# A change to a kernel

A Trainium2 kernel in raw Bass for eight cores. Each change is traced through the code before it is run; then its result is given, and at the end why.

## The inputs

From the reference program:

~~~python
D_MODEL = 1024
BATCH = 1
SEQ = 1024
DEPTH = 1
CHUNK = 64
EPS = 1e-6
A_WIDTH = 512
CONV_WIDTH_A = 3
N_HEADS = 8
N_KV_HEADS = 2
HEAD_DIM = 64
WINDOW = 128
WINDOW_CHUNKS = WINDOW // CHUNK
SGU_LEN = 128
SGU_GROUPS = 4
SGU_WIDTH = 512
SGU_GROUP_DIM = SGU_WIDTH // SGU_GROUPS
N_BRANCH = 3
BRANCH_WIDTH = 512
D_FF = 2816
CONV_WIDTH_F = 3
SPLIT_SIZES = (A_WIDTH, A_WIDTH, A_WIDTH,
               N_HEADS * HEAD_DIM, N_KV_HEADS * HEAD_DIM, N_KV_HEADS * HEAD_DIM,
               SGU_WIDTH, SGU_WIDTH,
               N_BRANCH * D_MODEL)
D_IN = sum(SPLIT_SIZES)
SPLIT_POINTS = [int(c) for c in np.cumsum(SPLIT_SIZES)[:-1]]
kernel_name = 'hybrid_gated_conv_swa_sgu_convffn'
_drawn_inputs = setup_inputs
def setup_inputs(seed: int = 0) -> dict:
    key = jax.random.key(seed)
    ks = jax.random.split(key, 17)
    f32 = jnp.float32
    nrm = lambda k, shape, scale: jax.random.normal(k, shape, f32) * scale
    return {
        'x': nrm(ks[0], (BATCH, SEQ, D_MODEL), 1.0),
        'mix_norm_g': 1.0 + nrm(ks[1], (DEPTH, D_MODEL), 0.02),
        'w_in': nrm(ks[2], (DEPTH, D_MODEL, D_IN), D_MODEL ** -0.5),
        'b_in': nrm(ks[3], (DEPTH, D_IN), 0.02),
        'conv_a_w': nrm(ks[4], (DEPTH, CONV_WIDTH_A, A_WIDTH), CONV_WIDTH_A ** -0.5),
        'q_norm_g': 1.0 + nrm(ks[5], (DEPTH, HEAD_DIM), 0.02),
        'k_norm_g': 1.0 + nrm(ks[6], (DEPTH, HEAD_DIM), 0.02),
        'attn_sink': nrm(ks[7], (DEPTH, N_HEADS), 0.5),
        'sgu_norm_g': 1.0 + nrm(ks[8], (DEPTH, SGU_WIDTH), 0.02),
        'sgu_w': nrm(ks[9], (DEPTH, SGU_GROUPS, SGU_LEN, SGU_LEN), SGU_LEN ** -0.5),
        'sgu_b': 1.0 + nrm(ks[10], (DEPTH, SGU_GROUPS, SGU_LEN), 0.02),
        'w_branch': nrm(ks[11], (DEPTH, N_BRANCH, BRANCH_WIDTH, D_MODEL), BRANCH_WIDTH ** -0.5),
        'w_out': nrm(ks[12], (DEPTH, D_MODEL, D_MODEL), D_MODEL ** -0.5),
        'ffn_norm_g': 1.0 + nrm(ks[13], (DEPTH, D_MODEL), 0.02),
        'w_up': nrm(ks[14], (DEPTH, D_MODEL, 2 * D_FF), D_MODEL ** -0.5),
        'conv_f_w': nrm(ks[15], (DEPTH, CONV_WIDTH_F, 2 * D_FF), CONV_WIDTH_F ** -0.5),
        'w_down': nrm(ks[16], (DEPTH, D_FF, D_MODEL), D_FF ** -0.5),
    }
def setup_inputs(seed=0):
    import zlib
    import numpy as np
    out = dict(_drawn_inputs(seed))
    spreads = {}
    factors = {'q_norm_g': 8.0,
     'k_norm_g': 8.0,
     'attn_sink': 8.0,
     'sgu_norm_g': 8.0,
     'sgu_b': 8.0,
     'ffn_norm_g': 4.257}
    for name, (base, spread) in spreads.items():
        noise = np.random.default_rng([zlib.crc32(name.encode()), seed]).standard_normal(out[name].shape)
        drawn = base * np.exp(spread * noise) if base else spread * noise
        out[name] = __import__('jax').numpy.asarray(drawn.astype(out[name].dtype))
    for name, factor in factors.items():
        out[name] = (out[name] * factor).astype(out[name].dtype)
    return out
~~~

## The kernel

This version passes the check below. Parts that the changes do not touch are left out, as marked.

~~~python
from contextlib import ExitStack
import concourse.bass as bass
from concourse import mybir
F32 = mybir.dt.float32
F32R = mybir.dt.float32r
ALU = mybir.AluOpType
ACT = mybir.ActivationFunctionType
AX_X = mybir.AxisListType.X
CORES = 8
P = 128
SEQ = 1024
D = 1024
KD = D // P
BR = 512
KB = BR // P
OWN = SEQ // CORES
FRAME = 2 * OWN
HALO = 2
W = HALO + OWN
WA = 2 * HALO + OWN
T2 = FRAME - W
HD = 64
CHUNK = 64
SG = 4
SVV = BR + P
FF_TILES = 22
EPS = 1e-6
TILES = 10
BLOCK = KD * P
RING = 8
SPLIT = 3
EARLY_DOWN = (9, 11, 13)
C_MIX, C_FFN, C_BIAS = 0, 8, 16
N_BIAS = 45
C_CONVF = C_BIAS + N_BIAS
C_CONVA = C_CONVF + 2 * FF_TILES * 3
C_QG = C_CONVA + KB * 3
C_KG, C_SGU, C_SINK, C_MASK = C_QG + 1, C_QG + 2, C_QG + 6, C_QG + 16
C_HEADS = C_QG + 17
C_IDENT = C_HEADS + P
N_CONST = C_IDENT + P
Z_K, Z_Q, Z_U, Z_A, Z_GA, Z_GC, Z_GB, Z_OUT, Z_UP = 0, 1, 5, 9, 21, 37, 53, 69, 77
Z_END = Z_UP + 2 * FF_TILES
BIAS_OF = {Z_K: 0, Z_Q: 1, Z_U: 5, Z_GC: 9, Z_A: 17, Z_GA: 29, Z_GB: 37}
ACT_READS = list(range(Z_U, Z_A)) + list(range(Z_A, Z_GA, 3)) + list(range(Z_GA, Z_OUT, 2))
DVE_READS = [z for z in range(Z_END) if z not in ACT_READS]
DOWN_UNITS = FF_TILES // 2
SVV_UNITS = 3
STREAM = [("kq", i) for i in range(3)] + [("u", i) for i in range(2)] + [("a", i) for i in range(6)]
STREAM += [("svv", i) for i in range(SVV_UNITS)]
for _stage in ("ga", "gc", "gb"):
    STREAM += [(_stage, i) for i in range(KD)]
STREAM += [("out", i) for i in range(KD // 2)]
for _r in range(FF_TILES):
    STREAM += [("up", _r)]
    if _r in EARLY_DOWN:
        STREAM += [("down", EARLY_DOWN.index(_r))]
STREAM += [("down", i) for i in range(SPLIT, DOWN_UNITS)]
POOL_SPLITS = [0] + [SVV_UNITS + i for i in range(SPLIT)]
UNIT = {name: n for n, name in enumerate(STREAM)}
def unit_of(z):
    for z0, stage in ((Z_UP, "up"), (Z_OUT, "out"), (Z_GB, "gb"), (Z_GC, "gc"), (Z_GA, "ga"), (Z_A, "a"), (Z_U, "u"),
                      (Z_K, "kq")):
        if z >= z0:
            return UNIT[stage, (z - z0) // 2], (z - z0) % 2 * BLOCK
LAST_Z = {unit_of(z)[0]: z for z in range(Z_END)}
class Count:
    def __init__(self):
        self.n = 0
    def up(self):
        self.n += 1
        return self.n
def hybrid_layer(nc, x, w_kq, w_svv, w_u, w_gc, w_a, w_ga, w_gb, w_out, w_up, w_down, const, rows, sgu_wt,
                 alibi, out):
    with ExitStack() as ctx:
        def sb(name, shape, dt=F32):
            return ctx.enter_context(nc.sbuf_tensor(name, shape, dt))
        def sem(name):
            return ctx.enter_context(nc.semaphore(name))
        ring = sb("ring", [P, RING, 2 * BLOCK])
        split_hi = sb("split_hi", [P, SPLIT * 2 * BLOCK], F32R)
        split_lo = sb("split_lo", [P, SPLIT * 2 * BLOCK], F32R)
        const_sb = sb("const_sb", [P, N_CONST])
        rows_sb = sb("rows_sb", [P, SVV + SG * W])
        sgu_wt_sb = sb("sgu_wt_sb", [P, SG, P])
        ones = sb("ones", [P, P])
        eps = sb("eps", [P, 1])
        power = sb("power", [P, 1])
        xt = sb("xt", [P, KD, FRAME])
        rms_x = sb("rms_x", [P, FRAME])
        rs_x = sb("rs_x", [P, FRAME])
        h = sb("h", [P, KD, FRAME])
        k_own = sb("k_own", [P, 2, FRAME])
        q_main = sb("q_main", [P, 2, 4, CHUNK])
        q_halo = sb("q_halo", [P, P])
# ... lines 96 to 110 left out
        x1 = sb("x1", [P, KD, W])
# ... lines 112 to 115 left out
        h_hi = parts_hi[:, 0:KD * FRAME].rearrange("p (k t) -> p k t", k=KD)
        h_lo = parts_lo[:, 0:KD * FRAME].rearrange("p (k t) -> p k t", k=KD)
        act_hi = parts_hi[:, :].rearrange("p (k t) -> p k t", k=FF_TILES)
        act_lo = parts_lo[:, :].rearrange("p (k t) -> p k t", k=FF_TILES)
        probs = sb("probs", [P, TILES * P])
        x1_sq = h[:, :, 0:W]
        xg = ring[:, RING - 1, :].rearrange("p (k t) -> p k t", k=KD)
        a_c, a_ch = (t[:, :, :].rearrange("p k t -> p (k t)")[:, 0:KB * WA].rearrange("p (j t) -> p j t", j=KB)
                     for t in (merged, x1))
        scratch = sb("scratch", [P, 4 * FRAME + 4 * 4 * W])
        place = [0]
        def short(n):
            place[0] += n
            assert place[0] <= scratch.shape[1]
            return scratch[:, place[0] - n:place[0]]
        x_sq = short(KD * FRAME).rearrange("p (k t) -> p k t", k=KD)
        place[0] = 0
        k_raw, k_sq, rms_k, rs_k = (short(FRAME) for _ in range(4))
        q_raw, q_sq, rms_q, rs_q = (short(4 * W) for _ in range(4))
# ... lines 135 to 143 left out
        psum = ctx.enter_context(nc.psum_tensor("psum", [P, 8, 512], F32))
        def bank(n, width):
            return psum[:, n, 0:width]
# ... lines 147 to 149 left out
        def col(c):
            return const_sb[:, c:c + 1]
        def bias(z0, i):
            return col(C_BIAS + BIAS_OF[z0] + i)
        ident = const_sb[:, C_IDENT:C_IDENT + P]
        head_ones = const_sb[:, C_HEADS:C_HEADS + P]
        unit_in = [sem(f"unit_in{n}") for n in range(RING)]
        x_in = [sem(f"x_in{n}") for n in range(4)]
        const_in = sem("const_in")
        rows_in = sem("rows_in")
        sgu_wt_in = sem("sgu_wt_in")
        alibi_in = sem("alibi_in")
        k_in = sem("k_in")
        heads_in = sem("heads_in")
        out_done = sem("out_done")
        made = sem("made")
        masked = sem("masked")
        x_squared = sem("x_squared")
        x_gained = sem("x_gained")
        x_added = sem("x_added")
        x_summed = sem("x_summed")
        x_rooted = sem("x_rooted")
        x_scale = sem("x_scale")
        h_ready = sem("h_ready")
        h_split = sem("h_split")
        split_hi_done = sem("split_hi_done")
        split_done = sem("split_done")
        pool_split = sem("pool_split")
        z_done = sem("z_done")
        act_read = sem("act_read")
        dve_read = sem("dve_read")
        qk_biased = sem("qk_biased")
        qk_squared = sem("qk_squared")
        qk_summed = sem("qk_summed")
        qk_rooted = sem("qk_rooted")
        k_ready = sem("k_ready")
        q_ready = sem("q_ready")
        sv_done = sem("sv_done")
# ... lines 188 to 223 left out
        def read_of(z):
            return (act_read, ACT_READS.index(z) + 1) if z in ACT_READS else (dve_read, DVE_READS.index(z) + 1)
        def split_index(n):
            stage, i = STREAM[n]
            return i if stage == "svv" else SVV_UNITS + i
        def loaded(n):
            return unit_in[n % RING], 16 * (n // RING + 1)
        def split_wait(i):
            if i in POOL_SPLITS:
                return pool_split, POOL_SPLITS.index(i) + 1
            return split_done, i + 1 - sum(p < i for p in POOL_SPLITS)
        def freed(n):
            return split_wait(split_index(n)) if STREAM[n][0] in ("svv", "down") else (z_done, LAST_Z[n] + 1)
        def unit_width(n):
            return KD * SVV - 2 * 2 * BLOCK if STREAM[n] == ("svv", 2) else 2 * BLOCK
# ... lines 239 to 241 left out
        block = ctx.enter_context(nc.Block())
        @block.sync
        def _(sp):
            pairs = {"kq": w_kq, "u": w_u, "a": w_a, "out": w_out, "up": w_up, "down": w_down}
            gated = {"gc": w_gc, "ga": w_ga, "gb": w_gb}
            def load(n):
                stage, i = STREAM[n]
                if n >= RING:
                    sp.wait_ge(*freed(n - RING))
                if n == RING - 1:
                    sp.wait_ge(z_done, Z_U)
                    sp.wait_ge(h_ready, KD)
                slot = ring[:, n % RING, :]
                if (stage, i) == ("kq", 2):
                    dst, src = slot[:, 0:BLOCK], w_kq[4]
                elif stage == "svv":
                    dst, src = slot[:, 0:unit_width(n)], w_svv[:, i * 2 * BLOCK:i * 2 * BLOCK + unit_width(n)]
                elif stage in gated:
                    dst, src = slot[:, 0:BLOCK + BR], gated[stage][i]
                else:
                    dst = slot.rearrange("p (b n) -> p b n", b=2)
                    src = pairs[stage][2 * i:2 * i + 2].rearrange("b p n -> p b n")
                sp.dma_start(dst, src).then_inc(unit_in[n % RING], 16)
            def load_x(n):
                sp.dma_start(xt[:, 2 * n:2 * n + 2, :], x[:, 2 * n:2 * n + 2, :]).then_inc(x_in[n], 16)
            load_x(0)
            sp.dma_start(const_sb[:, 0:C_HEADS], const[:, 0:C_HEADS]).then_inc(const_in, 16)
            sp.dma_start(ring[:, 0, 0:BLOCK], w_kq[0]).then_inc(k_in, 16)
            for n in range(1, 4):
                load_x(n)
            sp.dma_start(ring[:, 0, BLOCK:2 * BLOCK], w_kq[1]).then_inc(unit_in[0], 16)
            load(1)
            sp.dma_start(const_sb[:, C_HEADS:N_CONST], const[:, C_HEADS:N_CONST]).then_inc(heads_in, 16)
            for n in range(2, len(STREAM)):
                load(n)
                if STREAM[n] == ("svv", SVV_UNITS - 1):
                    sp.dma_start(rows_sb[:, :], rows.to_broadcast([P, SVV + SG * W])).then_inc(rows_in, 16)
                    sp.dma_start(sgu_wt_sb[:, :, :], sgu_wt).then_inc(sgu_wt_in, 16)
                if STREAM[n] == ("ga", 1):
                    sp.dma_start(probs[:, :], alibi).then_inc(alibi_in, 16)
            for half in range(2):
                cols = slice(half * 512, (half + 1) * 512)
                sp.wait_ge(out_ready, half + 1)
                sp.dma_start(out[:, cols], x1_rows[:, cols]).then_inc(out_done, 16)
            sp.wait_ge(out_done, 32)
        @block.gpsimd
        def _(pool):
            pool.memset(ones[:, :], 1.0).then_inc(made, 1)
            pool.memset(eps[:, :], EPS).then_inc(made, 1)
            pool.memset(power[:, :], -0.5).then_inc(made, 1)
            pool.memset(q_halo[:, :], 0.0).then_inc(made, 1)
            pool.wait_ge(made, 4)
            pool.memset(k_own[HD:P, 0, :], 0.0).then_inc(made, 1)
            pool.wait_ge(made, 5)
            pool.memset(k_own[0:HD, 1, :], 0.0).then_inc(made, 1)
            pool.wait_ge(made, 6)
            def split_unit(n):
                part = split_slot(n)
                pool.wait_ge(split_hi_done, split_index(n) + 1)
                pool.tensor_tensor(split_lo[:, part], ring[:, n % RING, :], split_hi[:, part].bitcast(F32),
                                   ALU.subtract).then_inc(pool_split, 1)
                pool.wait_ge(*split_wait(split_index(n)))
            split_unit(UNIT["svv", 0])
            pool.wait_ge(sgu_wt_in, 16)
            pool.memset(sgu_wt_sb[CHUNK:P, :, 0:CHUNK], 0.0).then_inc(masked, 1)
            pool.wait_ge(masked, 1)
            for grp in range(2):
                pool.wait_ge(sv_squared, grp + 1)
                pool.tensor_scalar(meansq[:, grp:grp + 1], sumsq[:, grp:grp + 1], 1.0 / BR, EPS,
                                   ALU.mult, ALU.add).then_inc(sv_mean, 1)
                pool.wait_ge(sv_mean, grp + 1)
                pool.tensor_tensor(rs_sv[:, grp:grp + 1], meansq[:, grp:grp + 1], power[:, :],
                                   ALU.pow).then_inc(sv_scale, 1)
            pool.wait_ge(sv_biased, 4)
            pool.wait_ge(sv_scale, 2)
            pool.tensor_copy(v_mid[0:HD, :], sv[0:HD, 1, BR:SVV]).then_inc(v_ready, 1)
            pool.wait_ge(v_ready, 1)
            pool.tensor_copy(v_mid[HD:P, :], sv[HD:P, 0, BR:SVV]).then_inc(v_ready, 1)
            pool.wait_ge(v_ready, 2)
            for i in range(1, KD):
                pool.wait_ge(x1_squared, i + 1)
                pool.tensor_tensor(x1_sq[:, 0, :], x1_sq[:, 0, :], x1_sq[:, i, :], ALU.add).then_inc(x1_added, 1)
                pool.wait_ge(x1_added, i)
            for d in range(SPLIT):
                split_unit(UNIT["down", d])
        @block.scalar
        def _(act):
            def split_unit(n):
                stage, i = STREAM[n]
                act.wait_ge(*loaded(n))
                if stage == "down" and i >= SPLIT:
                    act.wait_ge(down_used, i - SPLIT + 1)
                elif stage == "down":
                    act.wait_ge(sv_done, 4)
                act.activation(split_hi[:, split_slot(n)], ring[:, n % RING, 0:unit_width(n)],
                               ACT.Copy).then_inc(split_hi_done, 1)
            def read(z, dst, func, c, width=W):
                act.wait_ge(z_done, z + 1)
                act.activation(dst, bank(z % 4, width), func, bias=col(C_BIAS + c)).then_inc(act_read, 1)
            for n in range(4):
                act.wait_ge(x_in[n], 16)
                act.activation(x_sq[:, 2 * n:2 * n + 2, :], xt[:, 2 * n:2 * n + 2, :], ACT.Square).then_inc(x_squared, 1)
            act.wait_ge(made, 2)
            act.wait_ge(x_summed, 1)
            act.activation(rms_x[:, :], bank(5, FRAME), ACT.Sqrt, bias=eps[:, :], scale=1.0 / D).then_inc(x_rooted, 1)
            act.wait_ge(const_in, 16)
            def add_bias(z, rows_of, squares_of):
                act.wait_ge(*read_of(z))
                act.activation(squares_of, rows_of, ACT.Square, bias=col(C_BIAS + z)).then_inc(qk_squared, 1)
                act.activation(rows_of, rows_of, ACT.Identity, bias=col(C_BIAS + z)).then_inc(qk_biased, 1)
            add_bias(Z_K, k_raw, k_sq)
            act.wait_ge(h_ready, KD)
            act.activation(h_hi, h[:, :, :], ACT.Copy).then_inc(h_split, 1)
            for j in range(4):
                add_bias(Z_Q + j, q_raw[:, j * W:(j + 1) * W], q_sq[:, j * W:(j + 1) * W])
            act.wait_ge(qk_summed, 1)
            act.activation(rms_k, bank(4, FRAME), ACT.Sqrt, bias=eps[:, :], scale=1.0 / HD).then_inc(qk_rooted, 1)
            for g in range(SG):
                read(Z_U + g, u[:, g, :], ACT.Gelu_apprx_tanh, BIAS_OF[Z_U] + g)
            for j in range(KB):
                read(Z_A + 3 * j, a_c[:, j, :], ACT.Identity, BIAS_OF[Z_A] + 3 * j, WA)
                if j == 0:
                    act.wait_ge(qk_summed, 2)
                    act.activation(rms_q.rearrange("p (a b) -> p a b", a=2), psum[:, 6:8, 0:2 * W], ACT.Sqrt,
                                   bias=eps[:, :], scale=1.0 / HD).then_inc(qk_rooted, 1)
                if j == KB - 2:
                    for i in range(SVV_UNITS):
                        split_unit(UNIT["svv", i])
            for grp in range(2):
                rows_v = sv[:, grp, 0:BR]
                act.wait_ge(sv_biased, 2 * grp + 2)
# ... lines 373 to 417 left out
        def _(dve):
            n = Count()
            def stepped(instruction):
                instruction.then_inc(dve_step, 1)
                dve.wait_ge(dve_step, n.up())
            def split_unit(m):
                part = split_slot(m)
                dve.wait_ge(split_hi_done, split_index(m) + 1)
                dve.tensor_tensor(split_lo[:, part], ring[:, m % RING, 0:unit_width(m)], split_hi[:, part].bitcast(F32),
                                  ALU.subtract).then_inc(split_done, 1)
            dve.wait_ge(const_in, 16)
            adds = 0
            for c in range(4):
                dve.wait_ge(x_in[c], 16)
                for k in range(2 * c, 2 * c + 2):
                    dve.tensor_scalar(xg[:, k, :], xt[:, k, :], col(C_MIX + k), None, ALU.mult).then_inc(x_gained, 1)
                dve.wait_ge(x_squared, c + 1)
                for k in range(max(2 * c, 1), 2 * c + 2):
                    if adds:
                        dve.wait_ge(x_added, adds)
                    dve.tensor_tensor(x_sq[:, 0, :], x_sq[:, 0, :], x_sq[:, k, :], ALU.add).then_inc(x_added, 1)
                    adds += 1
            dve.tensor_scalar(q_scale[:, :], col(C_QG), HD ** -0.5, None, ALU.mult).then_inc(dve_step, 1)
            n.up()
            dve.wait_ge(x_rooted, 1)
            dve.reciprocal(rs_x[:, :], rms_x[:, :]).then_inc(x_scale, 1)
            dve.wait_ge(x_scale, 1)
            def scale_product(z, dst, width=W):
                dve.wait_ge(z_done, z + 1)
                dve.tensor_tensor(dst, bank(z % 4, width), rs_x[:, FRAME - width:FRAME], ALU.mult).then_inc(dve_read, 1)
            scale_product(Z_K, k_raw, FRAME)
            scale_product(Z_Q, q_raw[:, 0:W])
            dve.wait_ge(x_gained, KD)
            for k in range(KD):
                dve.tensor_tensor(h[:, k, :], xg[:, k, :], rs_x[:, :], ALU.mult).then_inc(h_ready, 1)
            for j in range(1, 4):
                scale_product(Z_Q + j, q_raw[:, j * W:(j + 1) * W])
            dve.wait_ge(h_split, 1)
            dve.wait_ge(h_ready, KD)
            dve.tensor_tensor(h_lo, h[:, :, :], h_hi.bitcast(F32), ALU.subtract).then_inc(h_split, 1)
            dve.wait_ge(qk_rooted, 1)
            stepped(dve.reciprocal(rs_k, rms_k))
            dve.wait_ge(made, 6)
            dve.wait_ge(qk_biased, 1)
            for g in range(2):
                half = slice(g * HD, (g + 1) * HD)
                dve.scalar_tensor_tensor(out=k_own[half, g, :], in0=k_raw[half, :], scalar=const_sb[half, C_KG:C_KG + 1],
                                         in1=rs_k[half, :], op0=ALU.mult, op1=ALU.mult).then_inc(k_ready, 1)
            def norm_q(j):
                dve.wait_ge(qk_rooted, 2)
                dve.wait_ge(qk_biased, 5)
                every = slice(j * W, (j + 1) * W)
                main, halo = slice(j * W + HALO, (j + 1) * W), slice(j * W, j * W + HALO)
                stepped(dve.reciprocal(rs_q[:, every], rms_q[:, every]))
                dve.scalar_tensor_tensor(out=q_main[:, :, j, :], in0=q_raw[:, main].rearrange("p (c t) -> p c t", t=CHUNK),
                                         scalar=q_scale[:, :], in1=rs_q[:, main].rearrange("p (c t) -> p c t", t=CHUNK),
                                         op0=ALU.mult, op1=ALU.mult).then_inc(q_ready, 1)
                dve.scalar_tensor_tensor(out=q_halo[:, j * HALO:(j + 1) * HALO], in0=q_raw[:, halo], scalar=q_scale[:, :],
                                         in1=rs_q[:, halo], op0=ALU.mult, op1=ALU.mult).then_inc(q_ready, 1)
# ... lines 477 to 482 left out
            def branch_a(j):
                z = Z_A + 3 * j
                dve.wait_ge(*read_of(z))
                dve.wait_ge(z_done, z + 2)
                dve.scalar_tensor_tensor(out=a_ch[:, j, :], in0=bank((z + 1) % 4, WA), scalar=bias(Z_A, 3 * j + 1),
                                         in1=a_c[:, j, :], op0=ALU.add, op1=ALU.mult).then_inc(dve_read, 1)
                dve.wait_ge(*read_of(z + 1))
                stepped(dve.tensor_scalar(a_ch[:, j, 0:2 * HALO], a_ch[:, j, 0:2 * HALO], col(C_MASK), None, ALU.mult))
                taps(y_a[:, j, :], a_ch[:, j, :], W, C_CONVA + 3 * j, dve_step)
                dve.wait_ge(dve_step, n.up())
                dve.wait_ge(z_done, z + 3)
                dve.scalar_tensor_tensor(out=y_a[:, j, :], in0=bank((z + 2) % 4, W), scalar=bias(Z_A, 3 * j + 2),
                                         in1=y_a[:, j, :], op0=ALU.add, op1=ALU.mult).then_inc(dve_read, 1)
            for j in range(KB):
                branch_a(j)
                if j in (1, 2):
                    norm_q(j - 1)
                if j == KB - 2:
                    split_unit(UNIT["svv", 1])
                    split_unit(UNIT["svv", 2])
            norm_q(2)
            norm_q(3)
            dve.wait_ge(rows_in, 16)
            for grp in range(2):
                for half in range(2):
                    cols = slice(half * SVV // 2, (half + 1) * SVV // 2)
                    dve.wait_ge(sv_done, 2 * grp + half + 1)
                    dve.tensor_tensor(sv[:, grp, cols], bank(4 + 2 * grp + half, SVV // 2), rows_sb[:, cols],
                                      ALU.add).then_inc(sv_biased, 1)
# ... lines 512 to 587 left out
            for i in range(KD):
                z = Z_OUT + i
                dve.wait_ge(z_done, z + 1)
                dve.tensor_tensor(x1[:, i, :], bank(z % 4, W), xt[:, i, T2:FRAME], ALU.add).then_inc(dve_read, 1)
                dve.wait_ge(*read_of(z))
                dve.tensor_scalar(x1_g[:, i, :], x1[:, i, :], col(C_FFN + i), None, ALU.mult).then_inc(x1_gained, 1)
            dve.wait_ge(x1_rooted, 1)
            stepped(dve.reciprocal(rs_x1[:, :], rms_x1[:, :]))
# ... lines 596 to 619 left out
            for half in range(2):
                cols = slice(half * 512, (half + 1) * 512)
                dve.wait_ge(down_done, half + 1)
                dve.tensor_tensor(x1_rows[:, cols], bank(4 + half, 512), x1_rows[:, cols], ALU.add).then_inc(out_ready, 1)
        @block.tensor
        def _(pe):
            def product(z, moving, width=W, tiles=KD, first=0, ready=None):
                n, at = unit_of(z)
                pe.wait_ge(*((k_in, 16) if z == Z_K else loaded(n)))
                if z >= 4:
                    pe.wait_ge(*read_of(z - 4))
                for k in range(tiles):
                    if ready:
                        pe.wait_ge(*ready(k))
                    mm = pe.matmul(bank(z % 4, width), ring[:, n % RING, at + k * P:at + (k + 1) * P],
                                   moving[:, k, first:first + width], start=k == 0, stop=k == tiles - 1)
                mm.then_inc(z_done, 1)
            def from_h(z, width=W):
                product(z, h, width, first=FRAME - width, ready=lambda k: (h_ready, k + 1))
            def from_xg(z, width=W):
                product(z, xg, width, first=FRAME - width, ready=lambda k: (x_gained, k + 1))
            def sums(dst, of, squares):
                return pe.matmul(dst, of, squares, start=True, stop=True)
            from_xg(Z_K, FRAME)
            pe.wait_ge(made, 1)
            pe.wait_ge(x_added, KD - 1)
            sums(bank(5, FRAME), ones[:, :], x_sq[:, 0, :]).then_inc(x_summed, 1)
            for j in range(4):
                from_xg(Z_Q + j)
            pe.wait_ge(heads_in, 16)
            pe.wait_ge(qk_squared, 1)
            sums(bank(4, FRAME), head_ones, k_sq).then_inc(qk_summed, 1)
            for g in range(SG):
                from_h(Z_U + g)
            pe.wait_ge(qk_squared, 5)
            sums(bank(6, 2 * W), head_ones, q_sq[:, 0:2 * W])
            sums(bank(7, 2 * W), head_ones, q_sq[:, 2 * W:4 * W]).then_inc(qk_summed, 1)
            def conv_products(j):
                from_h(Z_A + 3 * j, WA)
                from_h(Z_A + 3 * j + 1, WA)
                from_h(Z_A + 3 * j + 2)
            for j in range(KB):
                conv_products(j)
            pe.wait_ge(h_split, 2)
            pe.wait_ge(qk_rooted, 2)
            for grp in range(2):
                tokens = slice(grp * OWN, (grp + 1) * OWN)
                for half in range(2):
# ... lines 668 to 689 left out
            def score():
                pe.wait_ge(q_ready, 8)
                pe.wait_ge(k_ready, 2)
                pe.wait_ge(qk_rooted, 2)
                pe.wait_ge(mix_read, 2)
                for c in range(2):
                    window = ((OWN, CHUNK), (CHUNK, CHUNK)) if c == 0 else ((OWN, P),)
                    for g in range(2):
                        for pair in range(2):
                            at = (2 * g + pair) * P
                            for first, width in window:
                                pe.matmul(psum[:, 4 + c, at:at + width],
                                          q_main[:, c, 2 * pair:2 * pair + 2, :].rearrange("p j t -> p (j t)"),
                                          k_own[:, g, first:first + width], start=True, stop=True)
                                at += width
                for g in range(2):
                    mm = pe.matmul(psum[:, 6, g * P:(g + 1) * P], q_halo[:, :], k_own[:, g, 0:P], start=True, stop=True)
                mm.then_inc(scored, 1)
# ... lines 708 to 774 left out
def build(nc, shapes):
    args = [nc.dram_tensor(k, s, F32, kind="ExternalInput").ap() for k, s in shapes]
    out = nc.dram_tensor("out", (OWN, D), F32, kind="ExternalOutput").ap()
    hybrid_layer(nc, *args, out)
def kernel(**inputs):
# ... lines 780 to 786 left out
    half = np.arange(HD)
# ... lines 788 to 795 left out
    def gated(n, rows):
        return np.concatenate([blocks(w_in, gate_cols[n]), blocks(wb[n][rows], every)], axis=2)
# ... lines 798 to 823 left out
    shared = {
        "w_kq": blocks(w_in, np.concatenate([ko + tile, q_cols])),
        "w_svv": w_in[:, svv_cols].reshape(KD, P, SVV).transpose(1, 0, 2).reshape(P, KD * SVV),
        "w_u": blocks(w_in, u_cols),
        "w_gc": gated(2, np.arange(BR)),
        "w_a": blocks(w_in, a_cols),
# ... lines 830 to 835 left out
    rows = np.concatenate([b_in[svv_cols], np.concatenate([sgu_b[:, P - HALO:], sgu_b], axis=1).reshape(-1)])[None, :]
    sgu_wt = a["sgu_w"][0].transpose(2, 0, 1)
    padded = np.concatenate([np.zeros((OWN, D), f), a["x"][0]])
    in_maps = []
    shared = {k: np.ascontiguousarray(v) for k, v in shared.items()}
    rows, sgu_wt = np.ascontiguousarray(rows), np.ascontiguousarray(sgu_wt)
    for core in range(CORES):
        frame = padded[core * OWN:core * OWN + FRAME]
        const = np.concatenate([
            a["mix_norm_g"][0].reshape(KD, P).T, a["ffn_norm_g"][0].reshape(KD, P).T, b_in[bias_cols].reshape(-1, P).T,
            conv_f, conv_a, np.tile(a["q_norm_g"][0], 2)[:, None], np.tile(a["k_norm_g"][0], 2)[:, None],
# ... lines 847 to 849 left out
        if core == 0:
            alibi[np.broadcast_to(key[None] < OWN, alibi.shape)] = -1e30
        in_maps.append({
            "x": np.ascontiguousarray(frame.reshape(FRAME, KD, P).transpose(2, 1, 0)), **shared,
            "const": np.ascontiguousarray(const), "rows": rows, "sgu_wt": sgu_wt,
            "alibi": np.ascontiguousarray(alibi.reshape(P, TILES * P)),
        })
# ... lines 857 to 862 left out
~~~

## The check

Each version is built for the chip and then run in the instruction-level simulator with its race detector on. The run must end, and the outputs must be finite and agree with the reference within bounds. A version can fail by a data race, a semaphore race, a deadlock, NaN or inf, wrong values, a read of memory that it has not written, or a refusal by the build. The simulator fills memory that was never written with NaN and refuses most reads of bytes that still belong to an earlier tile. The race detector takes semaphore waits and drains, with what follows from them, as order. Queue order serves between TensorE's matmuls and transposes, except in the row-tile case below; on another engine it does not order a compute instruction's write after an earlier compute instruction's read, whatever the distance. It also counts as data races, when nothing orders them, two engines on one PSUM bank and 32-partition quadrant, reads included; two matmuls from different row tiles of one tiling mode into one bank and quadrant; and two Pool instructions in which different Q7 cores both read or both write the same 16 partitions, the cores being counted from each operand's start partition. A wait on an engine's compute instruction covers its earlier compute instructions. Most reads of SBUF or PSUM bytes last written under another tensor's name are refused, padding included.

## Change 1, to the kernel above

~~~diff
--- before.py
+++ after.py
@@ -18,7 +18,7 @@
 HALO = 2
 W = HALO + OWN
 WA = 2 * HALO + OWN
-T2 = FRAME - W
+TP = FRAME - WA
 HD = 64
 CHUNK = 64
 SG = 4
@@ -39,15 +39,15 @@
 C_HEADS = C_QG + 17
 C_IDENT = C_HEADS + P
 N_CONST = C_IDENT + P
-Z_K, Z_Q, Z_U, Z_A, Z_GA, Z_GC, Z_GB, Z_OUT, Z_UP = 0, 1, 5, 9, 21, 37, 53, 69, 77
+Z_Q, Z_U, Z_K, Z_A, Z_GA, Z_GC, Z_GB, Z_OUT, Z_UP = 0, 4, 8, 9, 21, 37, 53, 69, 77
 Z_END = Z_UP + 2 * FF_TILES
 BIAS_OF = {Z_K: 0, Z_Q: 1, Z_U: 5, Z_GC: 9, Z_A: 17, Z_GA: 29, Z_GB: 37}
 ACT_READS = list(range(Z_U, Z_A)) + list(range(Z_A, Z_GA, 3)) + list(range(Z_GA, Z_OUT, 2))
 DVE_READS = [z for z in range(Z_END) if z not in ACT_READS]
 DOWN_UNITS = FF_TILES // 2
 SVV_UNITS = 3
-STREAM = [("kq", i) for i in range(3)] + [("u", i) for i in range(2)] + [("a", i) for i in range(6)]
-STREAM += [("svv", i) for i in range(SVV_UNITS)]
+STREAM = [("q", 0), ("q", 1), ("u", 0), ("u", 1), ("k", 0), ("a", 0), ("a", 1), ("a", 2)]
+STREAM += [("svv", 0), ("a", 3), ("svv", 1), ("a", 4), ("svv", 2), ("a", 5)]
 for _stage in ("ga", "gc", "gb"):
     STREAM += [(_stage, i) for i in range(KD)]
 STREAM += [("out", i) for i in range(KD // 2)]
@@ -56,11 +56,11 @@
     if _r in EARLY_DOWN:
         STREAM += [("down", EARLY_DOWN.index(_r))]
 STREAM += [("down", i) for i in range(SPLIT, DOWN_UNITS)]
-POOL_SPLITS = [0] + [SVV_UNITS + i for i in range(SPLIT)]
+POOL_SPLITS = [SVV_UNITS + i for i in range(SPLIT)]
 UNIT = {name: n for n, name in enumerate(STREAM)}
 def unit_of(z):
-    for z0, stage in ((Z_UP, "up"), (Z_OUT, "out"), (Z_GB, "gb"), (Z_GC, "gc"), (Z_GA, "ga"), (Z_A, "a"), (Z_U, "u"),
-                      (Z_K, "kq")):
+    for z0, stage in ((Z_UP, "up"), (Z_OUT, "out"), (Z_GB, "gb"), (Z_GC, "gc"), (Z_GA, "ga"), (Z_A, "a"), (Z_K, "k"),
+                      (Z_U, "u"), (Z_Q, "q")):
         if z >= z0:
             return UNIT[stage, (z - z0) // 2], (z - z0) % 2 * BLOCK
 LAST_Z = {unit_of(z)[0]: z for z in range(Z_END)}
@@ -70,7 +70,7 @@
     def up(self):
         self.n += 1
         return self.n
-def hybrid_layer(nc, x, w_kq, w_svv, w_u, w_gc, w_a, w_ga, w_gb, w_out, w_up, w_down, const, rows, sgu_wt,
+def hybrid_layer(nc, x_own, x_prev, w_kq, w_svv, w_u, w_gc, w_a, w_ga, w_gb, w_out, w_up, w_down, const, rows, sgu_wt,
                  alibi, out):
     with ExitStack() as ctx:
         def sb(name, shape, dt=F32):
@@ -86,7 +86,8 @@
         ones = sb("ones", [P, P])
         eps = sb("eps", [P, 1])
         power = sb("power", [P, 1])
-        xt = sb("xt", [P, KD, FRAME])
+        xo = sb("xo", [P, KD, WA])
+        xp = sb("xp", [P, KD, TP])
         rms_x = sb("rms_x", [P, FRAME])
         rs_x = sb("rs_x", [P, FRAME])
         h = sb("h", [P, KD, FRAME])
@@ -119,7 +120,7 @@
         act_lo = parts_lo[:, :].rearrange("p (k t) -> p k t", k=FF_TILES)
         probs = sb("probs", [P, TILES * P])
         x1_sq = h[:, :, 0:W]
-        xg = ring[:, RING - 1, :].rearrange("p (k t) -> p k t", k=KD)
+        xg = ring[:, RING - 1, 0:KD * WA].rearrange("p (k t) -> p k t", k=KD)
         a_c, a_ch = (t[:, :, :].rearrange("p k t -> p (k t)")[:, 0:KB * WA].rearrange("p (j t) -> p j t", j=KB)
                      for t in (merged, x1))
         scratch = sb("scratch", [P, 4 * FRAME + 4 * 4 * W])
@@ -128,7 +129,8 @@
             place[0] += n
             assert place[0] <= scratch.shape[1]
             return scratch[:, place[0] - n:place[0]]
-        x_sq = short(KD * FRAME).rearrange("p (k t) -> p k t", k=KD)
+        x_sq = short(KD * WA).rearrange("p (k t) -> p k t", k=KD)
+        xp_sq = probs[:, 0:KD * TP].rearrange("p (k t) -> p k t", k=KD)
         place[0] = 0
         k_raw, k_sq, rms_k, rs_k = (short(FRAME) for _ in range(4))
         q_raw, q_sq, rms_q, rs_q = (short(4 * W) for _ in range(4))
@@ -159,7 +161,8 @@
         rows_in = sem("rows_in")
         sgu_wt_in = sem("sgu_wt_in")
         alibi_in = sem("alibi_in")
-        k_in = sem("k_in")
+        first_in = [sem(f"first_in{n}") for n in range(3)]
+        xp_in = sem("xp_in")
         heads_in = sem("heads_in")
         out_done = sem("out_done")
         made = sem("made")
@@ -171,6 +174,7 @@
         x_rooted = sem("x_rooted")
         x_scale = sem("x_scale")
         h_ready = sem("h_ready")
+        hp_ready = sem("hp_ready")
         h_split = sem("h_split")
         split_hi_done = sem("split_hi_done")
         split_done = sem("split_done")
@@ -178,10 +182,13 @@
         z_done = sem("z_done")
         act_read = sem("act_read")
         dve_read = sem("dve_read")
-        qk_biased = sem("qk_biased")
-        qk_squared = sem("qk_squared")
-        qk_summed = sem("qk_summed")
-        qk_rooted = sem("qk_rooted")
+        q_squared = sem("q_squared")
+        q_biased = sem("q_biased")
+        q_summed = sem("q_summed")
+        q_rooted = sem("q_rooted")
+        k_squared = sem("k_squared")
+        k_summed = sem("k_summed")
+        k_rooted = sem("k_rooted")
         k_ready = sem("k_ready")
         q_ready = sem("q_ready")
         sv_done = sem("sv_done")
@@ -242,7 +249,7 @@
         block = ctx.enter_context(nc.Block())
         @block.sync
         def _(sp):
-            pairs = {"kq": w_kq, "u": w_u, "a": w_a, "out": w_out, "up": w_up, "down": w_down}
+            pairs = {"u": w_u, "a": w_a, "out": w_out, "up": w_up, "down": w_down}
             gated = {"gc": w_gc, "ga": w_ga, "gb": w_gb}
             def load(n):
                 stage, i = STREAM[n]
@@ -252,8 +259,8 @@
                     sp.wait_ge(z_done, Z_U)
                     sp.wait_ge(h_ready, KD)
                 slot = ring[:, n % RING, :]
-                if (stage, i) == ("kq", 2):
-                    dst, src = slot[:, 0:BLOCK], w_kq[4]
+                if stage == "k":
+                    dst, src = slot[:, 0:BLOCK], w_kq[0]
                 elif stage == "svv":
                     dst, src = slot[:, 0:unit_width(n)], w_svv[:, i * 2 * BLOCK:i * 2 * BLOCK + unit_width(n)]
                 elif stage in gated:
@@ -263,16 +270,24 @@
                     src = pairs[stage][2 * i:2 * i + 2].rearrange("b p n -> p b n")
                 sp.dma_start(dst, src).then_inc(unit_in[n % RING], 16)
             def load_x(n):
-                sp.dma_start(xt[:, 2 * n:2 * n + 2, :], x[:, 2 * n:2 * n + 2, :]).then_inc(x_in[n], 16)
+                sp.dma_start(xo[:, 2 * n:2 * n + 2, :], x_own[n]).then_inc(x_in[n], 16)
+            def load_q(j, first, past, done):
+                at = j % 2 * BLOCK
+                sp.dma_start(ring[:, j // 2, at + first:at + past], w_kq[1 + j][:, first:past]).then_inc(done, 16)
             load_x(0)
             sp.dma_start(const_sb[:, 0:C_HEADS], const[:, 0:C_HEADS]).then_inc(const_in, 16)
-            sp.dma_start(ring[:, 0, 0:BLOCK], w_kq[0]).then_inc(k_in, 16)
-            for n in range(1, 4):
-                load_x(n)
-            sp.dma_start(ring[:, 0, BLOCK:2 * BLOCK], w_kq[1]).then_inc(unit_in[0], 16)
-            load(1)
+            load_q(0, 0, BLOCK // 2, first_in[0])
+            load_x(1)
+            load_x(2)
+            load_q(0, BLOCK // 2, BLOCK, first_in[1])
+            load_x(3)
+            load_q(1, 0, BLOCK, unit_in[0])
+            load_q(2, 0, BLOCK, first_in[2])
+            load_q(3, 0, BLOCK, unit_in[1])
+            sp.dma_start(xp[:, :, :], x_prev).then_inc(xp_in, 16)
+            load(2)
             sp.dma_start(const_sb[:, C_HEADS:N_CONST], const[:, C_HEADS:N_CONST]).then_inc(heads_in, 16)
-            for n in range(2, len(STREAM)):
+            for n in range(3, len(STREAM)):
                 load(n)
                 if STREAM[n] == ("svv", SVV_UNITS - 1):
                     sp.dma_start(rows_sb[:, :], rows.to_broadcast([P, SVV + SG * W])).then_inc(rows_in, 16)
@@ -301,7 +316,6 @@
                 pool.tensor_tensor(split_lo[:, part], ring[:, n % RING, :], split_hi[:, part].bitcast(F32),
                                    ALU.subtract).then_inc(pool_split, 1)
                 pool.wait_ge(*split_wait(split_index(n)))
-            split_unit(UNIT["svv", 0])
             pool.wait_ge(sgu_wt_in, 16)
             pool.memset(sgu_wt_sb[CHUNK:P, :, 0:CHUNK], 0.0).then_inc(masked, 1)
             pool.wait_ge(masked, 1)
@@ -340,33 +354,42 @@
                 act.activation(dst, bank(z % 4, width), func, bias=col(C_BIAS + c)).then_inc(act_read, 1)
             for n in range(4):
                 act.wait_ge(x_in[n], 16)
-                act.activation(x_sq[:, 2 * n:2 * n + 2, :], xt[:, 2 * n:2 * n + 2, :], ACT.Square).then_inc(x_squared, 1)
+                act.activation(x_sq[:, 2 * n:2 * n + 2, :], xo[:, 2 * n:2 * n + 2, :], ACT.Square).then_inc(x_squared, 1)
             act.wait_ge(made, 2)
             act.wait_ge(x_summed, 1)
-            act.activation(rms_x[:, :], bank(5, FRAME), ACT.Sqrt, bias=eps[:, :], scale=1.0 / D).then_inc(x_rooted, 1)
+            act.activation(rms_x[:, TP:FRAME], bank(5, WA), ACT.Sqrt, bias=eps[:, :], scale=1.0 / D).then_inc(x_rooted, 1)
             act.wait_ge(const_in, 16)
-            def add_bias(z, rows_of, squares_of):
-                act.wait_ge(*read_of(z))
-                act.activation(squares_of, rows_of, ACT.Square, bias=col(C_BIAS + z)).then_inc(qk_squared, 1)
-                act.activation(rows_of, rows_of, ACT.Identity, bias=col(C_BIAS + z)).then_inc(qk_biased, 1)
-            add_bias(Z_K, k_raw, k_sq)
-            act.wait_ge(h_ready, KD)
-            act.activation(h_hi, h[:, :, :], ACT.Copy).then_inc(h_split, 1)
-            for j in range(4):
-                add_bias(Z_Q + j, q_raw[:, j * W:(j + 1) * W], q_sq[:, j * W:(j + 1) * W])
-            act.wait_ge(qk_summed, 1)
-            act.activation(rms_k, bank(4, FRAME), ACT.Sqrt, bias=eps[:, :], scale=1.0 / HD).then_inc(qk_rooted, 1)
+            def bias_q(j):
+                rows_q = q_raw[:, j * W:(j + 1) * W]
+                act.wait_ge(*read_of(Z_Q + j))
+                act.activation(q_sq[:, j * W:(j + 1) * W], rows_q, ACT.Square,
+                               bias=bias(Z_Q, j)).then_inc(q_squared, 1)
+                act.activation(rows_q, rows_q, ACT.Identity, bias=bias(Z_Q, j)).then_inc(q_biased, 1)
+            bias_q(0)
+            act.wait_ge(xp_in, 16)
+            act.activation(xp_sq, xp[:, :, :], ACT.Square).then_inc(x_squared, 1)
+            for j in range(1, 4):
+                bias_q(j)
+            act.wait_ge(q_summed, 1)
+            act.activation(rms_q.rearrange("p (a b) -> p a b", a=2), psum[:, 6:8, 0:2 * W], ACT.Sqrt,
+                           bias=eps[:, :], scale=1.0 / HD).then_inc(q_rooted, 1)
+            act.wait_ge(x_summed, 2)
+            act.activation(rms_x[:, 0:TP], bank(5, TP), ACT.Sqrt, bias=eps[:, :], scale=1.0 / D).then_inc(x_rooted, 1)
             for g in range(SG):
                 read(Z_U + g, u[:, g, :], ACT.Gelu_apprx_tanh, BIAS_OF[Z_U] + g)
+            act.wait_ge(h_ready, KD)
+            act.wait_ge(hp_ready, KD)
+            act.activation(h_hi, h[:, :, :], ACT.Copy).then_inc(h_split, 1)
+            act.wait_ge(z_done, Z_K + 1)
+            act.activation(k_sq, bank(Z_K % 4, FRAME), ACT.Square, bias=bias(Z_K, 0)).then_inc(k_squared, 1)
+            read(Z_K, k_raw, ACT.Identity, BIAS_OF[Z_K], FRAME)
             for j in range(KB):
                 read(Z_A + 3 * j, a_c[:, j, :], ACT.Identity, BIAS_OF[Z_A] + 3 * j, WA)
                 if j == 0:
-                    act.wait_ge(qk_summed, 2)
-                    act.activation(rms_q.rearrange("p (a b) -> p a b", a=2), psum[:, 6:8, 0:2 * W], ACT.Sqrt,
-                                   bias=eps[:, :], scale=1.0 / HD).then_inc(qk_rooted, 1)
-                if j == KB - 2:
-                    for i in range(SVV_UNITS):
-                        split_unit(UNIT["svv", i])
+                    act.wait_ge(k_summed, 1)
+                    act.activation(rms_k, bank(4, FRAME), ACT.Sqrt, bias=eps[:, :], scale=1.0 / HD).then_inc(k_rooted, 1)
+                else:
+                    split_unit(UNIT["svv", j - 1])
             for grp in range(2):
                 rows_v = sv[:, grp, 0:BR]
                 act.wait_ge(sv_biased, 2 * grp + 2)
@@ -426,46 +449,53 @@
                 dve.tensor_tensor(split_lo[:, part], ring[:, m % RING, 0:unit_width(m)], split_hi[:, part].bitcast(F32),
                                   ALU.subtract).then_inc(split_done, 1)
             dve.wait_ge(const_in, 16)
-            adds = 0
             for c in range(4):
                 dve.wait_ge(x_in[c], 16)
                 for k in range(2 * c, 2 * c + 2):
-                    dve.tensor_scalar(xg[:, k, :], xt[:, k, :], col(C_MIX + k), None, ALU.mult).then_inc(x_gained, 1)
+                    dve.tensor_scalar(xg[:, k, :], xo[:, k, :], col(C_MIX + k), None, ALU.mult).then_inc(x_gained, 1)
                 dve.wait_ge(x_squared, c + 1)
                 for k in range(max(2 * c, 1), 2 * c + 2):
-                    if adds:
-                        dve.wait_ge(x_added, adds)
+                    if k > 1:
+                        dve.wait_ge(x_added, k - 1)
                     dve.tensor_tensor(x_sq[:, 0, :], x_sq[:, 0, :], x_sq[:, k, :], ALU.add).then_inc(x_added, 1)
-                    adds += 1
             dve.tensor_scalar(q_scale[:, :], col(C_QG), HD ** -0.5, None, ALU.mult).then_inc(dve_step, 1)
             n.up()
             dve.wait_ge(x_rooted, 1)
-            dve.reciprocal(rs_x[:, :], rms_x[:, :]).then_inc(x_scale, 1)
+            dve.reciprocal(rs_x[:, TP:FRAME], rms_x[:, TP:FRAME]).then_inc(x_scale, 1)
             dve.wait_ge(x_scale, 1)
             def scale_product(z, dst, width=W):
                 dve.wait_ge(z_done, z + 1)
                 dve.tensor_tensor(dst, bank(z % 4, width), rs_x[:, FRAME - width:FRAME], ALU.mult).then_inc(dve_read, 1)
-            scale_product(Z_K, k_raw, FRAME)
             scale_product(Z_Q, q_raw[:, 0:W])
             dve.wait_ge(x_gained, KD)
             for k in range(KD):
-                dve.tensor_tensor(h[:, k, :], xg[:, k, :], rs_x[:, :], ALU.mult).then_inc(h_ready, 1)
+                dve.tensor_tensor(h[:, k, TP:FRAME], xg[:, k, :], rs_x[:, TP:FRAME], ALU.mult).then_inc(h_ready, 1)
             for j in range(1, 4):
                 scale_product(Z_Q + j, q_raw[:, j * W:(j + 1) * W])
-            dve.wait_ge(h_split, 1)
-            dve.wait_ge(h_ready, KD)
-            dve.tensor_tensor(h_lo, h[:, :, :], h_hi.bitcast(F32), ALU.subtract).then_inc(h_split, 1)
-            dve.wait_ge(qk_rooted, 1)
-            stepped(dve.reciprocal(rs_k, rms_k))
-            dve.wait_ge(made, 6)
-            dve.wait_ge(qk_biased, 1)
-            for g in range(2):
-                half = slice(g * HD, (g + 1) * HD)
-                dve.scalar_tensor_tensor(out=k_own[half, g, :], in0=k_raw[half, :], scalar=const_sb[half, C_KG:C_KG + 1],
-                                         in1=rs_k[half, :], op0=ALU.mult, op1=ALU.mult).then_inc(k_ready, 1)
+            dve.wait_ge(x_squared, 5)
+            for k in range(1, KD):
+                if k > 1:
+                    dve.wait_ge(x_added, KD + k - 2)
+                dve.tensor_tensor(xp_sq[:, 0, :], xp_sq[:, 0, :], xp_sq[:, k, :], ALU.add).then_inc(x_added, 1)
+            dve.wait_ge(x_rooted, 2)
+            dve.reciprocal(rs_x[:, 0:TP], rms_x[:, 0:TP]).then_inc(x_scale, 1)
+            dve.wait_ge(x_scale, 2)
+            for k in range(KD):
+                dve.scalar_tensor_tensor(out=h[:, k, 0:TP], in0=xp[:, k, :], scalar=col(C_MIX + k), in1=rs_x[:, 0:TP],
+                                         op0=ALU.mult, op1=ALU.mult).then_inc(hp_ready, 1)
+            def norm_k():
+                dve.wait_ge(k_rooted, 1)
+                stepped(dve.reciprocal(rs_k, rms_k))
+                dve.wait_ge(made, 6)
+                dve.wait_ge(*read_of(Z_K))
+                for g in range(2):
+                    half = slice(g * HD, (g + 1) * HD)
+                    dve.scalar_tensor_tensor(out=k_own[half, g, :], in0=k_raw[half, :],
+                                             scalar=const_sb[half, C_KG:C_KG + 1], in1=rs_k[half, :],
+                                             op0=ALU.mult, op1=ALU.mult).then_inc(k_ready, 1)
             def norm_q(j):
-                dve.wait_ge(qk_rooted, 2)
-                dve.wait_ge(qk_biased, 5)
+                dve.wait_ge(q_rooted, 1)
+                dve.wait_ge(q_biased, 4)
                 every = slice(j * W, (j + 1) * W)
                 main, halo = slice(j * W + HALO, (j + 1) * W), slice(j * W, j * W + HALO)
                 stepped(dve.reciprocal(rs_q[:, every], rms_q[:, every]))
@@ -493,15 +523,19 @@
                 dve.wait_ge(z_done, z + 3)
                 dve.scalar_tensor_tensor(out=y_a[:, j, :], in0=bank((z + 2) % 4, W), scalar=bias(Z_A, 3 * j + 2),
                                          in1=y_a[:, j, :], op0=ALU.add, op1=ALU.mult).then_inc(dve_read, 1)
+            dve.wait_ge(made, 6)
+            for j in range(4):
+                norm_q(j)
+            dve.wait_ge(h_split, 1)
+            dve.wait_ge(h_ready, KD)
+            dve.wait_ge(hp_ready, KD)
+            dve.tensor_tensor(h_lo, h[:, :, :], h_hi.bitcast(F32), ALU.subtract).then_inc(h_split, 1)
             for j in range(KB):
                 branch_a(j)
-                if j in (1, 2):
-                    norm_q(j - 1)
-                if j == KB - 2:
-                    split_unit(UNIT["svv", 1])
-                    split_unit(UNIT["svv", 2])
-            norm_q(2)
-            norm_q(3)
+                if j == 0:
+                    norm_k()
+                else:
+                    split_unit(UNIT["svv", j - 1])
             dve.wait_ge(rows_in, 16)
             for grp in range(2):
                 for half in range(2):
@@ -588,7 +622,7 @@
             for i in range(KD):
                 z = Z_OUT + i
                 dve.wait_ge(z_done, z + 1)
-                dve.tensor_tensor(x1[:, i, :], bank(z % 4, W), xt[:, i, T2:FRAME], ALU.add).then_inc(dve_read, 1)
+                dve.tensor_tensor(x1[:, i, :], bank(z % 4, W), xo[:, i, WA - W:WA], ALU.add).then_inc(dve_read, 1)
                 dve.wait_ge(*read_of(z))
                 dve.tensor_scalar(x1_g[:, i, :], x1[:, i, :], col(C_FFN + i), None, ALU.mult).then_inc(x1_gained, 1)
             dve.wait_ge(x1_rooted, 1)
@@ -625,43 +659,59 @@
         def _(pe):
             def product(z, moving, width=W, tiles=KD, first=0, ready=None):
                 n, at = unit_of(z)
-                pe.wait_ge(*((k_in, 16) if z == Z_K else loaded(n)))
+                if z == Z_Q:
+                    pe.wait_ge(first_in[0], 16)
+                elif z == Z_Q + 2:
+                    pe.wait_ge(first_in[2], 16)
+                else:
+                    pe.wait_ge(*loaded(n))
                 if z >= 4:
                     pe.wait_ge(*read_of(z - 4))
                 for k in range(tiles):
                     if ready:
                         pe.wait_ge(*ready(k))
+                    if z == Z_Q and k == KD // 2:
+                        pe.wait_ge(first_in[1], 16)
                     mm = pe.matmul(bank(z % 4, width), ring[:, n % RING, at + k * P:at + (k + 1) * P],
                                    moving[:, k, first:first + width], start=k == 0, stop=k == tiles - 1)
                 mm.then_inc(z_done, 1)
             def from_h(z, width=W):
                 product(z, h, width, first=FRAME - width, ready=lambda k: (h_ready, k + 1))
             def from_xg(z, width=W):
-                product(z, xg, width, first=FRAME - width, ready=lambda k: (x_gained, k + 1))
+                product(z, xg, width, first=WA - width, ready=lambda k: (x_gained, k + 1))
             def sums(dst, of, squares):
                 return pe.matmul(dst, of, squares, start=True, stop=True)
-            from_xg(Z_K, FRAME)
+            from_xg(Z_Q)
             pe.wait_ge(made, 1)
             pe.wait_ge(x_added, KD - 1)
-            sums(bank(5, FRAME), ones[:, :], x_sq[:, 0, :]).then_inc(x_summed, 1)
-            for j in range(4):
+            sums(bank(5, WA), ones[:, :], x_sq[:, 0, :]).then_inc(x_summed, 1)
+            for j in range(1, 4):
                 from_xg(Z_Q + j)
+            from_h(Z_U)
+            from_h(Z_U + 1)
             pe.wait_ge(heads_in, 16)
-            pe.wait_ge(qk_squared, 1)
-            sums(bank(4, FRAME), head_ones, k_sq).then_inc(qk_summed, 1)
-            for g in range(SG):
-                from_h(Z_U + g)
-            pe.wait_ge(qk_squared, 5)
+            pe.wait_ge(q_squared, 4)
             sums(bank(6, 2 * W), head_ones, q_sq[:, 0:2 * W])
-            sums(bank(7, 2 * W), head_ones, q_sq[:, 2 * W:4 * W]).then_inc(qk_summed, 1)
+            sums(bank(7, 2 * W), head_ones, q_sq[:, 2 * W:4 * W]).then_inc(q_summed, 1)
+            from_h(Z_U + 2)
+            pe.wait_ge(x_rooted, 1)
+            pe.wait_ge(x_added, 2 * (KD - 1))
+            sums(bank(5, TP), ones[:, :], xp_sq[:, 0, :]).then_inc(x_summed, 1)
+            from_h(Z_U + 3)
+            product(Z_K, h, FRAME, ready=lambda k: (hp_ready, k + 1))
             def conv_products(j):
                 from_h(Z_A + 3 * j, WA)
                 from_h(Z_A + 3 * j + 1, WA)
                 from_h(Z_A + 3 * j + 2)
             for j in range(KB):
                 conv_products(j)
+                if j == 0:
+                    pe.wait_ge(k_squared, 1)
+                    sums(bank(4, FRAME), head_ones, k_sq).then_inc(k_summed, 1)
             pe.wait_ge(h_split, 2)
-            pe.wait_ge(qk_rooted, 2)
+            pe.wait_ge(x_rooted, 2)
+            pe.wait_ge(q_rooted, 1)
+            pe.wait_ge(k_rooted, 1)
             for grp in range(2):
                 tokens = slice(grp * OWN, (grp + 1) * OWN)
                 for half in range(2):
@@ -690,7 +740,6 @@
             def score():
                 pe.wait_ge(q_ready, 8)
                 pe.wait_ge(k_ready, 2)
-                pe.wait_ge(qk_rooted, 2)
                 pe.wait_ge(mix_read, 2)
                 for c in range(2):
                     window = ((OWN, CHUNK), (CHUNK, CHUNK)) if c == 0 else ((OWN, P),)
@@ -840,7 +889,8 @@
     shared = {k: np.ascontiguousarray(v) for k, v in shared.items()}
     rows, sgu_wt = np.ascontiguousarray(rows), np.ascontiguousarray(sgu_wt)
     for core in range(CORES):
-        frame = padded[core * OWN:core * OWN + FRAME]
+        frame = padded[core * OWN:core * OWN + FRAME].reshape(FRAME, KD, P).transpose(2, 1, 0)
+        own, prev = np.ascontiguousarray(frame[:, :, TP:]), np.ascontiguousarray(frame[:, :, 0:TP])
         const = np.concatenate([
             a["mix_norm_g"][0].reshape(KD, P).T, a["ffn_norm_g"][0].reshape(KD, P).T, b_in[bias_cols].reshape(-1, P).T,
             conv_f, conv_a, np.tile(a["q_norm_g"][0], 2)[:, None], np.tile(a["k_norm_g"][0], 2)[:, None],
@@ -850,7 +900,7 @@
         if core == 0:
             alibi[np.broadcast_to(key[None] < OWN, alibi.shape)] = -1e30
         in_maps.append({
-            "x": np.ascontiguousarray(frame.reshape(FRAME, KD, P).transpose(2, 1, 0)), **shared,
+            "x_own": np.ascontiguousarray(own.reshape(P, 4, 2 * WA).transpose(1, 0, 2)), "x_prev": prev, **shared,
             "const": np.ascontiguousarray(const), "rows": rows, "sgu_wt": sgu_wt,
             "alibi": np.ascontiguousarray(alibi.reshape(P, TILES * P)),
         })
~~~

### Trace

1. Hunks in order.
   - Constants: `TP = 256-132 = 124` replaces `T2`. The z order is Q 0-3, U 4-7, K 8, A 9-20.
   - STREAM units are q 0-1, u 2-3, k 4, a0-a2 5-7, svv0 8, a3 9, svv1 10, a4 11, svv2 12, a5 13, ga from 14. `POOL_SPLITS` is [3,4,5].
   - Buffers: `xt` becomes `xo` [P,8,132] and `xp` [P,8,124]. `xg` and `x_sq` narrow to 132 columns, and `xp_sq` lies in `probs`.
   - Semaphores: `first_in`, `xp_in`, `hp_ready`, and separate q and k counters.
   - SP: new first loads into ring slots 0 and 1.
   - Pool: loses the svv0 split.
   - ACT: new order, and K is read from PSUM bank 0.
   - DVE: second RMS half, `norm_k`, earlier `norm_q`, all svv splits.
   - PE: new order over banks 0-3, 4, 5, 6 and 7.
   - Host: `x_own` (4,P,264) and `x_prev` (P,8,124).

2. Space. `xo` plus `xp` is 8*(132+124) = 2048 floats, exactly the old `xt`. `x_sq` takes 1056 floats of the 3104 in `scratch`. `xp_sq` takes 992 of the 1280 in `probs`.

3. Are the first loads covered? z=0 waits `first_in[0]`, then `first_in[1]` at k=4, and column 4*128 = 512 is `BLOCK // 2`. z=1 waits `loaded(0)`, which is unit_in[0] at 16, set by `load_q(1,...)`. z=2 waits `first_in[2]`. z=3 waits unit_in[1] at 16. `w_kq[1 + j]` skips block 0, which is K. Each DMA has its own semaphore until load(8) and load(9), which come behind z_done 2 and 4. The next waits there are for 32, so no count mixes two flights.

4. Ring reuse. load(7) overwrites `xg`; it waits z_done 4 (every `from_xg`) and h_ready 8 (every DVE read of `xg`). load(10) waits z_done 6, load(11) 8, load(12) 9, load(13) 11, load(14) 13, load(15) 15. load(16) waits split_done 1, load(18) split_done 2, load(20) split_done 3. The first later down split of index 6 gives 7-3 = 4, after three svv splits on DVE. Pool's down splits 3, 4, 5 map to pool_split 1, 2, 3. The counts agree.

5. Could SP deadlock behind the splits? split_done 1 comes after branch_a(1), which needs z_done 15; those weights end at unit 7. split_done 2 follows branch_a(2), needing z_done 18, from units up to 11. split_done 3 follows branch_a(3), z_done 21, unit 13. All are issued before loads 16, 18 and 20 respectively. ACT's split of svv0 needs only unit 8.

6. Sums of the own half. The adds wait k-1: k=2 waits 1, k=7 waits 6, total 7. PE waits 7 and writes bank 5, ACT reads it, x_rooted becomes 1. DVE writes `q_raw` at floats 1024-1153, which overlap the tail of `x_sq[7]` (1024-1055). That add reached x_added 7, then PE, then x_summed, then x_rooted 1, which DVE waits on before writing.

7. Sums of the previous half. ACT squares `xp` after `xp_in`, and x_squared becomes 5. In DVE, k=1 needs no add wait, k=2 waits 8, k=7 waits 13, total 14. PE waits x_rooted 1 before rewriting bank 5 and x_added 14 before reading. ACT waits x_summed 2; DVE waits x_rooted 2, then writes `rs_x[:, 0:TP]`. Earlier reads of `rs_x` start at column 124 or 126, so no overlap occurs.

8. Does the alibi DMA race with `xp_sq`? It is issued after load(15), behind z_done 15. PE's read of `xp_sq` precedes product 7 in its queue, and that read waited for all adds. The printed lines close this.

9. PSUM. Product z waits `read_of(z-4)`. `ACT_READS` begins 4,5,6,7,8,9, matching ACT's U, K, A order, and DVE reads 0,1,2,3 first. K occupies bank 0 and has two ACT reads; z=12 waits for the second, which covers the first. Before the sv products PE waits x_rooted 2, q_rooted 1 and k_rooted 1, freeing banks 5, 6-7 and 4. The dropped `qk_rooted` wait in `score` is implied by these.

10. Cycle check over the engines. PE: z0, sum, z1-z3, z4, z5, q sums (q_squared 4), z6, xp sum, z7, K. The q squares need only dve_read 1-4, which DVE makes before touching `xp_sq`. ACT's xp square lies after `bias_q(0)` and needs only a DMA. K waits act_read 1, reached after x_summed 2, and hp_ready 8. ACT's h_hi follows the four Gelu reads and needs no K product. DVE's h_lo waits for that, then branch_a(0) uses z 9-11. PE issues the k sum after z=11; its k_squared comes before ACT's read of 9. `norm_k` follows. No cycle is found.

11. `h` readers. U products wait h_ready k+1 for columns 126-255. K reads all 256 columns: h_ready reached 8 earlier on PE and hp_ready is awaited tile by tile. h_hi and h_lo wait for both counts.

12. K in `scratch`: `k_raw`, `k_sq`, `rms_k` are floats 0-767, once `x_sq`. ACT's wait on x_summed 1 covers the DVE and PE users. `norm_k` waits act_read for K, and its bias index is 0. Q uses bias 1+j, and U uses 5+g. `made` 6 precedes the new early `norm_q`, so the `q_halo` memset is ordered. `q_scale` used dve_step 1 and the first `stepped` waits 2.

13. In `bias_q`, ACT squares `rows_q` into `q_sq` and then updates `rows_q` in place, with no wait between. Is the later write against the earlier read a new race? The deleted `add_bias` issued this same pair, operand for operand, so the pair's order is not altered; the Trainium skill gives ACT a strict FIFO queue, though that alone is not completion. This leaves slight doubt, since the check counts such a pair as unordered in general terms.

14. Operand shapes. `load_x` copies `x_own[n]`, [P,264], into `xo[:, 2*n:2*n+2, :]`, [P,2,132]. Bytes agree: row p of x_own[n] holds tiles 2n and 2n+1. The ranks differ, whereas the other printed loads match ranks. The Trainium skill does not say that a DMA needs equal ranks; both sides have 264 contiguous floats per partition. The doubt remains for the build.

15. Values. The residual `xo[:, i, 2:132]` is frame columns 126-255, as before. K now comes from normalised h, the same product with the scale applied earlier. Core 0's zero rows give sqrt(EPS), finite. Argument order follows `in_maps`.

16. Left out: `split_slot`, the sv products' waits, and overlays after `q_raw`. No verdict is drawn from them.

17. Forecast: the counts and orders close, and a pass is expected. The riskiest new access is `xp_sq` in `probs`, closed by the z_done 15 wait in load(15) and PE's x_added 14. The remaining risk is the rank difference in `load_x`, which would be met at the build.

Verdict before the run: it passes the check (chance of passing: 79 in 100).

### Result

The version passed the check. It also gave the right result on a Trainium2 chip.

## Why change 1 passed

A near version failed with a data race:

~~~text
RaceCondition: Single-core race (core 0)
WRITE(q_halo) without proper synchronization with prior op WRITE(q_halo) which is Pool instruction #8, but this WRITE is only synchronized with Pool instructions through #6.
Prior Instruction I-219 :  PL Memset out=[dt.float32@q_halo_set:[[128, 128], [1, 128]]] mode=Const constant=0  update:S[made]++1
[cut]
~~~

From that version to this one:

~~~diff
--- before.py
+++ after.py
@@ -57,5 +57,5 @@
         STREAM += [("down", EARLY_DOWN.index(_r))]
 STREAM += [("down", i) for i in range(SPLIT, DOWN_UNITS)]
-POOL_SPLITS = [0] + [SVV_UNITS + i for i in range(SPLIT)]
+POOL_SPLITS = [SVV_UNITS + i for i in range(SPLIT)]
 UNIT = {name: n for n, name in enumerate(STREAM)}
 def unit_of(z):
@@ -524,4 +524,5 @@
                 dve.scalar_tensor_tensor(out=y_a[:, j, :], in0=bank((z + 2) % 4, W), scalar=bias(Z_A, 3 * j + 2),
                                          in1=y_a[:, j, :], op0=ALU.add, op1=ALU.mult).then_inc(dve_read, 1)
+            dve.wait_ge(made, 6)
             for j in range(4):
                 norm_q(j)
~~~

The tight place is `q_halo`. Pool zeroes it with its fourth memset, which raises `made` to 4, and DVE's `norm_q` writes columns `j * HALO:(j + 1) * HALO` of the same buffer. In the kernel before the change, `dve.wait_ge(made, 6)` stood ahead of the `k_own` writes, which preceded every `norm_q`. The change moves that wait into `norm_k`, which runs after `branch_a(0)`, and moves all four `norm_q` calls ahead of it. The new `dve.wait_ge(made, 6)` just before `for j in range(4): norm_q(j)` restores the order, because `made` 6 is reached only after Pool's fourth memset.

The near version lacks that line. It also keeps 0 in `POOL_SPLITS`, a second fault apart from the reported race: load(16) would wait for `pool_split` 1, while Pool's first remaining split is of a down unit that SP loads only later. That line touches no access of `q_halo`. The message names WRITE(q_halo) against Pool's `Memset` of `q_halo`, instruction #8, with Pool known only through #6. The surviving order is likely ACT's `act.wait_ge(made, 2)`, passed on through `x_rooted`; that covers only `ones` and `eps`. The message does not print the second write; it is likely the `scalar_tensor_tensor` into `q_halo` in `norm_q(0)`. The deciding rule, that a write must be ordered after another engine's write by a semaphore, comes from the message and the check. If the memset landed late, it would erase the normalised halo queries; that outcome is not run.

The trace in hindsight. Step 12 decided it: "`made` 6 precedes the new early `norm_q`, so the `q_halo` memset is ordered". It gives the place one clause, and step 17 ranks `xp_sq` as the riskiest access instead, though the near version shows how `q_halo` breaks. Recounted: 7 and 14 adds, `z_done` 15 before load(15), and split waits 1, 2, 3 all hold; the split counts of step 4 rest on the new `POOL_SPLITS`, the other line that the near version lacks. The result settles two doubts. The in-place `rows_q` pair of step 13 raised no race, and the rank difference in `load_x` of step 14 was accepted by the build and gave right values, on the chip too. Step 16 drew nothing from left-out lines.

To carry over. When consumers are moved ahead of code that held a shared initialisation wait, check for each moved write that a wait covering the other engine's memset of that buffer still comes before it.
